# A change to a kernel

A Trainium2 kernel in raw Bass. Each change is traced through the code before it is run; then its result is given, and at the end why.

## The inputs

From the reference program:

~~~python
D_MODEL = 2048
BATCH = 1
SEQ = 256
DEPTH = 2
N_MIXERS = 2
PLE_DIM = 256
D_FF = ((8 * D_MODEL // 3 + 255) // 256) * 256
EPS = 1e-6
GM_WIDTH = D_MODEL
GM_CHUNK = 128
GM_HEAD_DIM = 128
GM_HEADS = GM_WIDTH // GM_HEAD_DIM
S5_WIDTH = D_MODEL
S5_GROUP = 16
S5_GROUPS = S5_WIDTH // S5_GROUP
S5_STATE = 64
DT_MIN = 1e-3
DT_MAX = 1e-1
N_A = (DEPTH + 1) // 2
N_B = DEPTH // 2
kernel_name = "hybrid_gmlp_s5_interleaved_trunk"
~~~

The reference program's inputs, by name, type and shape:

~~~text
x: float32 [1, 256, 2048]
p: float32 [2, 1, 256, 256]
norm_mix: float32 [2, 2048]
norm_ffn: float32 [2, 2048]
norm_ple: float32 [2, 2048]
norm_final: float32 [2048]
gm_w_in: float32 [1, 2048, 4096]
gm_ln_g: float32 [1, 2048]
gm_ln_b: float32 [1, 2048]
gm_w_s: float32 [1, 16, 128, 128]
gm_b_s: float32 [1, 16, 128]
gm_w_out: float32 [1, 2048, 2048]
s5_w_in: float32 [1, 2048, 2048]
s5_a_re: float32 [1, 128, 64]
s5_a_im: float32 [1, 128, 64]
s5_log_dt: float32 [1, 128]
s5_b_re: float32 [1, 128, 64, 16]
s5_b_im: float32 [1, 128, 64, 16]
s5_c_re: float32 [1, 128, 16, 64]
s5_c_im: float32 [1, 128, 16, 64]
s5_d: float32 [1, 2048]
s5_w_out: float32 [1, 2048, 4096]
ffn_w1: float32 [2, 2048, 5632]
ffn_w3: float32 [2, 2048, 5632]
ffn_w2: float32 [2, 5632, 2048]
ple_w_gate: float32 [2, 2048, 2048]
ple_w_proj: float32 [2, 256, 2048]
~~~

## The kernel

This version passes the check below. Parts that the changes do not touch are left out, as marked.

~~~python
import math
from contextlib import ExitStack
import concourse.bass as bass
from concourse import mybir
F32 = mybir.dt.float32
F32R = mybir.dt.float32r
I32 = mybir.dt.int32
ACT = mybir.ActivationFunctionType
ALU = mybir.AluOpType
AX = mybir.AxisListType
P = 128
TOK = 256
D = 2048
KB = D // P
DFF = 5632
NW = 512
QB = NW // P
NT = D // NW
TK = 2
RING = 4
PLE = 256
EPS = 1e-6
HEADS = 16
FA, FB = 6, 5
GROUPS = 128
CH = 16
ST = 64
T = 8
NC = TOK // T
PAIRS = GROUPS // 2
QP = 4
GB = 8
DUOS = KB // 2
DP = 2 * QP
STAGES = [("v", NT, 8), ("us", NT, 8), ("out0", NT, 8),
# ... lines 36 to 38 left out
PROJ_AT = 4
EARLY = [(n, j) for j in range(4) for n in (0, 1)] + [(2, j) for j in range(4)]
EARLY += [(n, j) for j in range(4, 8) for n in (0, 1, 2)]
def plan():
    order = []
    for name, cols, depth in STAGES:
        if name == "out1":
            order += [(name, n, j) for n, j in EARLY]
            order += [(name, n, j) for n in range(3, cols) for j in range(depth)]
        else:
            order += [(name, n, j) for n in range(cols) for j in range(depth)]
    return order
ORDER = plan()
TILES = len(ORDER)
INDEX = {key: t for t, key in enumerate(ORDER)}
DEPTH_OF = {name: depth for name, _, depth in STAGES}
def start(stage, n=0):
    return INDEX[stage, n, 0]
def end(stage, n):
    return INDEX[stage, n, DEPTH_OF[stage] - 1] + 1
def odd_up(stage, n):
    return stage[:2] == "up" and n % 2 == 1
def taken_by_dve(stage, n):
    return stage[:2] in ("dn",) or stage == "out0" or odd_up(stage, n)
COLUMNS = sorted(((end(s, n), s, n) for s, cols, _ in STAGES for n in range(cols)))
ACT_COUNT, Z_COUNT, X_COUNT = {}, {}, {}
# ... lines 65 to 71 left out
BANKS, OWNER = {}, {}
# ... lines 73 to 80 left out
TURN_OF = {key: c for c, key in OWNER.items()}
QUADS = [("x", n, n, 4 * n, 0, None, 4 + 2 * (n % 2)) for n in range(NT)]
def quads(stage, cols, block, row, after, per=1):
    for i, n in enumerate(cols):
        QUADS.append((stage, n, i, block + 4 * i, row, end(stage, n) + after, 4))
# ... lines 86 to 95 left out
FIRST_Q = {}
for i_, q_ in enumerate(QUADS):
    FIRST_Q.setdefault(q_[0], i_)
AFTER = {q_[5]: i_ for i_, q_ in enumerate(QUADS) if q_[5] is not None}
OPERAND = {"v": (0, "x"), "us": (0, "x"), "out0": (16, "us"), "up0a": (0, "out0"), "dn0a": (16, "up0a"),
           "up0b": (0, "out0"), "dn0b": (16, "up0b"), "gate0": (0, "dn0b"), "win": (24, "gate0"), "out1": (0, None),
           "up1a": (24, "out1"), "dn1a": (0, "up1a"), "up1b": (24, "out1"), "dn1b": (0, "up1b"), "gate1": (24, "dn1b")}
RMS = {"v": 0, "us": 0, "up0a": 1, "up0b": 1, "gate0": 2, "win": 3, "up1a": 4, "up1b": 4, "gate1": 5}
BUILD_A = [start("up0a", 2 * b) + 9 for b in range(FA)] + [start("dn0a", n) + 5 for n in range(NT)]
BUILD_A += [start("up0b", 2 * b) + 9 for b in range(FB)] + [start("dn0b") + 5]
BUILD_B = [t + 3 for t in BUILD_A]
CT_AT = [start("out0") + 12 + 4 * r for r in range(4)]
MIX_AT = [start("us", n) + 6 for n in range(NT)]
SET_AT = start("v", 1)
WT_AT = [start("v", 2) + 2, start("v", 2) + 6]
PT1_AT = start("up1a") + 5
W0 = start("win")
UT_AT = [W0 + 8 * n + 8 for n in range(NT)]
INTO_AT = [W0 + 8 * (d // 2) + 14 + d % 2 for d in range(DUOS)]
OUT_AT = [W0 + 8 * (d // 2) + 17 + 2 * (d % 2) for d in range(DUOS - 2)] + [W0 + 42, W0 + 43]
OUT_BANK = [6] * (DUOS - 2) + [4, 4]
YG_AT = [t + 5 for t in OUT_AT]
Y_AT = [t + 8 for t in OUT_AT]
DSET = [0, 1, 2, 0, 1, 0, 1, 0]
def set_before(d):
    return max((e for e in range(d) if DSET[e] == DSET[d]), default=None)
class Chain:
    def __init__(self, eng, sem):
        self.eng, self.sem, self.n = eng, sem, 0
    def __call__(self, ins):
        ins.then_inc(self.sem, 1)
        self.n += 1
        self.eng.wait_ge(self.sem, self.n)
def trunk(nc, x, p, norm_mix, norm_ffn, norm_ple, norm_final, gm_w_in, gm_ln_g, gm_ln_b, gm_w_s, gm_b_s,
# ... lines 130 to 132 left out
    with ctx:
        def sem(name):
            return ctx.enter_context(nc.semaphore(name))
        KBYTE = 1024
        ARENA = 207 * KBYTE
        base = (nc.sbuf_base + 63) // 64 * 64
        arena = ctx.enter_context(nc.sbuf_tensor("arena", [P, ARENA // 4], F32))
        top = [base]
        def place(name, shape, dt=F32, at=None):
            size = 4
            for s in shape[1:]:
                size *= s
            if at is None:
                at = top[0]
                top[0] += (size + 31) // 32 * 32
                assert top[0] <= base + ARENA, name
            return nc.alloc_sbuf_tensor_at(name, shape, dt, offset=at)
        X = place("X", [P, 2, D])
        op_at = top[0]
        OP = place("OP", [P, 40, 2 * TOK], F32R)
        RAW = place("RAW", [P, RING, TK * NW])
        WHI = place("WHI", [P, RING, TK * NW], F32R)
        WLO = place("WLO", [P, RING, TK * NW], F32R)
        s_at = top[0]
        S = place("S", [P, 2, NW])
        Z = place("Z", [P, 2, NW])
        pt_at = top[0]
        PT = place("PT", [P, 2, 2 * TOK], F32R)
        IDENT = place("IDENT", [P, P])
        VEC = place("VEC", [P, 8, KB])
        RC = place("RC", [P, 7, 2])
        ROOT = place("ROOT", [P, 2])
        MS = place("MS", [P, 2])
        MSQ = place("MSQ", [P, 2])
        RHO = place("RHO", [P, PAIRS])
        STAT = place("STAT", [P, 2, 4 * 6])
        MV = place("MV", [P, 2, 2])
        LNR = place("LNR", [P, 2, 1])
        EPSB = place("EPSB", [P, 1])
        BSC = place("BSC", [P, HEADS])
        MASKC = place("MASKC", [P, CH])
        HALF = place("HALF", [P, 2])
# ... lines 175 to 177 left out
        def f_view(name, shape, off, dt=F32):
            size = 4
            for s in shape[1:]:
                size *= s
            assert off * KBYTE + size <= 48 * KBYTE + 512, name
            return place(name, shape, dt, at=f_at + int(off * KBYTE))
        def op_view(name, shape, off, dt=F32):
            return place(name, shape, dt, at=op_at + int(off * KBYTE))
        WN = op_view("WN", [P, HEADS, P], 32)
        NAT = op_view("NAT", [P, P], 40)
        AN = op_view("AN", [PAIRS, 3, P], 41)
        LDN = op_view("LDN", [PAIRS, 2], 43)
        BS = op_view("BS", [HEADS, P], 43.5)
        PN = op_view("PN", [P, 2, PLE], 44)
        IOTA = op_view("IOTA", [P, 3, 32], 46)
        LG = op_view("LG", [P, 2, D], 64)
        V = f_view("V", [P, 2, D], 0)
        WT = f_view("WT", [P, HEADS, P], 16)
        LAMA = f_view("LAMA", [P, 2, PAIRS, T], 24)
        LAMD = f_view("LAMD", [P, 2, PAIRS, T], 28)
        PW = f_view("PW", [P, 18, PAIRS], 32)
        LP = f_view("LP", [P, 2, T + 1, PAIRS], 36.5)
        SCR = f_view("SCR", [P, 4, 4, PAIRS], 41.25)
        FAC = f_view("FAC", [P, 2, PAIRS], 46.5)
        TURN = f_view("TURN", [P, 2, PAIRS], 47)
        SA = f_view("SA", [P, 3, PAIRS], 47.5)
        PI = f_view("PI", [P, PAIRS], 48.25, I32)
        ROT = op_view("ROT", [P, 2, PAIRS, NC], 64)
        CN = f_view("CN", [P, 2, KB, ST], 0)
        CT = f_view("CT", [P, 2, PAIRS, CH], 8)
        RA = f_view("RA", [P, 2, PAIRS // 2, NC // 2], 32)
        RB = f_view("RB", [P, 2, PAIRS // 2, NC // 2], 36)
        ROTP = f_view("ROTP", [P, 5, 2, PAIRS], 42)
        QT = f_view("QT", [P, QP, 2, CH, T], 16)
        DT = f_view("DT", [P, QP, 2, CH, T], 20)
        QS = f_view("QS", [P, QP, 2, P], 32)
        EXP = f_view("EXP", [P, T, CH, T], 36)
        TA = f_view("TA", [P, QP, CH, T], 40)
        TB = f_view("TB", [P, QP, CH, T], 42)
        BBAR = f_view("BBAR", [P, 2, QP, CH], 44)
        BB = f_view("BB", [P, 2, QP, 2 * CH], 44.5)
        DG = f_view("DG", [P, CH, T], 45.5)
        BRAW = f_view("BRAW", [P, 2, QP, CH], 46)
        TQ = [f_view(f"TQ{i}", [P, 2, QP, 2, P], 8 * i) for i in range(2)]
        TD = [f_view(f"TD{i}", [P, 2, QP, 2, P], 16 + 8 * i) for i in range(2)] + [op_view("TD2", [P, 2, QP, 2, P], 8)]
        TKK = [f_view(f"TK{i}", [P, 2, GB, P], 32 + 8 * i) for i in range(2)] + [op_view("TK2", [P, 2, GB, P], 16)]
        TE = [op_view(f"TE{i}", [P, 2, DP, NC], 32 + 2 * i) for i in range(2)]
        CA = op_view("CA", [P, 2, DP * NC], 36)
        CB = op_view("CB", [P, 2, DP * NC], 38)
        CV = op_view("CV", [P, 2, DP * NC], 40)
        SD = [op_view(f"SD{i}", [P, 2, DP, NC], 42 + 2 * i) for i in range(2)]
        RT = [op_view(f"RT{i}", [P, DP, NC], 46 + i) for i in range(2)]
        UC = place("UC", [P, QB, T, NC], at=pt_at)
        UP = [op_view(f"UP{i}", [P, QB, GB, NC], 24 + 4 * i) for i in range(2)]
        YP = [place(f"YP{i}", [P, DP, 2, NC], at=s_at + 2 * KBYTE * i) for i in range(2)]
        YG = [place(f"YG{i}", [P, 2, T, NC], at=s_at + 2 * KBYTE * i) for i in range(2)]
        VAL = f_view("VAL", [P, 2, NW], 0)
        GF = f_view("GF", [P, D], 0)
        ON = f_view("ON", [P, 2, D], 8)
        PS = ctx.enter_context(nc.psum_tensor("PS", [P, 8, NW], F32))
        tabq = nc.dram_tensor("tabq", (KB, P, QP * 2 * P), F32).ap()
        tabd = nc.dram_tensor("tabd", (KB, P, QP * 2 * P), F32).ap()
        tabk = nc.dram_tensor("tabk", (KB, P, T * P), F32).ap()
        tabe = nc.dram_tensor("tabe", (2, P, PAIRS * NC), F32).ap()
        ud = nc.dram_tensor("ud", (NT, QB, P, T * NC), F32).ap()
        yd = nc.dram_tensor("yd", (DUOS, 2 * GB, CH, T, NC), F32).ap()
        raw_in = [sem(f"raw_in{s}") for s in range(RING)]
        hi_ready = sem("hi_ready")
        lo_ready = sem("lo_ready")
        split_used = sem("split_used")
        act_took = sem("act_took")
        z_ready = sem("z_ready")
# ... lines 250 to 310 left out
        up_in = [sem(f"up_in{d}") for d in range(2)]
        in_done = sem("in_done")
        inc_free = sem("inc_free")
        sd_ready = sem("sd_ready")
        out_of = sem("out_of")
        yp_ready = sem("yp_ready")
        yd_in = [sem(f"yd_in{i}") for i in range(2)]
        yg_in = [sem(f"yg_in{i}") for i in range(2)]
        y_hi = sem("y_hi")
        y_ready = sem("y_ready")
        g_in = sem("g_in")
        xg_ready = sem("xg_ready")
        on_v = sem("on_v")
        on_s = sem("on_s")
        out_done = sem("out_done")
        block = ctx.enter_context(nc.Block())
        def acc(stage, n):
            b = BANKS[stage, n]
            return PS[:, b:b + 2, :]
# ... lines 330 to 350 left out
        def _(sp):
            done = [0]
            def load():
                t = done[0]
                w, k, col = weight_of(*ORDER[t])
                if t >= RING:
                    sp.wait_ge(lo_ready, t - (RING - 1))
                sp.dma_start(RAW[:, t % RING, :].rearrange("p (k n) -> p k n", k=TK),
                             w.rearrange("(k p) n -> p k n", p=P)[:, k:k + TK, col:col + NW]).then_inc(raw_in[t % RING], 16)
                done[0] += 1
            def loads_to(t):
                while done[0] <= min(t, TILES - 1):
                    load()
            def load_x(n):
                sp.dma_start(X[:, :, NW * n:NW * n + NW],
                             x[0].rearrange("(h p) d -> p h d", p=P)[:, :, NW * n:NW * n + NW]).then_inc(x_in[n], 16)
# ... lines 367 to 376 left out
            for ri, cw in enumerate((s5_c_re, s5_c_im)):
                sp.dma_start(CN[:, ri, :, :], cw[0].rearrange("(b g) c s -> (g c) b s", g=GB)).then_inc(c_in, 16)
            def load_b(b):
                if b:
                    sp.wait_ge(b_used, b)
                for ri, bw in enumerate((s5_b_re, s5_b_im)):
                    sp.dma_start(BRAW[:, ri, :, :], bw[0].rearrange("(q g) s c -> (g s) q c", g=2)[:, QP * b:QP * b + QP, :]
                                 ).then_inc(b_in, 16)
# ... lines 385 to 407 left out
            def duo(table, d):
                return table[2 * d:2 * d + 2].rearrange("b p n -> p b n")
            def load_tq(d):
                if d >= 2:
                    sp.wait_ge(in_done, d - 1)
                sp.dma_start(TQ[d % 2][:, :, :, :, :].rearrange("p b q r n -> p b (q r n)"), duo(tabq, d)).then_inc(tq_in[d % 2], 16)
            def load_te(d):
                if d >= 2:
                    sp.wait_ge(sd_ready, d - 1)
                sp.dma_start(TE[d % 2][:, :, :, :].rearrange("p r q k -> p r (q k)"),
                             tabe.rearrange("r p n -> p r n")[:, :, DP * NC * d:DP * NC * (d + 1)]).then_inc(te_in[d % 2], 16)
            def load_td(d):
                if set_before(d) is not None:
                    sp.wait_ge(out_of, set_before(d) + 1)
                sp.dma_start(TD[DSET[d]][:, :, :, :, :].rearrange("p b q r n -> p b (q r n)"), duo(tabd, d)).then_inc(td_in[DSET[d]], 16)
            def load_tk(d):
                sp.dma_start(TKK[DSET[d]][:, :, :, :].rearrange("p b g n -> p (b g) n"),
                             tabk[2 * d:2 * d + 2].rearrange("b (g c) (j n) -> (c j) (b g) n", g=GB, j=T)).then_inc(td_in[DSET[d]], 16)
            g0 = start("gate0")
            loads_to(g0 + 10)
# ... lines 428 to 447 left out
            loads_to(W0 + 9)
            sp.wait_ge(split_used, W0)
            load_td(2)
            loads_to(W0 + 12)
# ... lines 452 to 478 left out
        def _(pool):
            step = Chain(pool, pool_chain)
            G_ = nc.gpsimd
# ... lines 482 to 579 left out
            def decay(d):
                G_.tensor_copy(RT[d % 2][:, :, 1:NC],
                               RHO[:, DP * d:DP * d + DP].unsqueeze(2).to_broadcast([P, DP, NC - 1])).then_inc(rt_ready, 1)
            pool.wait_ge(split_used, end("dn0b", NT - 1))
            for i in range(2):
# ... lines 585 to 597 left out
        def _(act):
            A_ = nc.scalar
            done = [0]
            def section():
                t = done[0]
                done[0] += 1
                if t >= TILES:
                    return
                act.wait_ge(raw_in[t % RING], 16 * (t // RING + 1))
                if t >= RING:
                    act.wait_ge(split_used, t - (RING - 1))
                A_.activation(WHI[:, t % RING, :], RAW[:, t % RING, :], ACT.Copy).then_inc(hi_ready, 1)
            def until(t):
                while done[0] < t + RING - 1:
                    section()
            def high(q):
                _, n, _, block_, row, _, bank = QUADS[q]
                for h in range(2):
                    act.wait_ge(turned, 2 * q + h + 1)
                    if row is None:
                        A_.activation(OP[:, block_ + 2 * h:block_ + 2 * h + 2, 0:TOK],
                                      PS[:, bank + h, :].rearrange("p (k t) -> p k t", t=TOK), ACT.Copy).then_inc(operand_hi, 1)
                    else:
                        for m in range(2):
# ... lines 622 to 625 left out
            def quad_of(stage, n, hook):
                q = FIRST_Q[stage] + n
                until(QUADS[q][5] + 1)
                high(q)
            def take(stage, n, dst, func, scaled=True):
                if scaled:
                    act.wait_ge(rc_ready, RMS[stage] + 1)
                act.wait_ge(split_used, end(stage, n))
                for th in range(2):
                    if scaled:
                        last = A_.activation(dst(th), acc(stage, n)[:, th, :], func, scale=RC[:, RMS[stage], th:th + 1])
                    else:
                        last = A_.activation(dst(th), acc(stage, n)[:, th, :], func)
                last.then_inc(act_took, 1)
            in_s = lambda th: S[:, th, :]
            in_z = lambda th: Z[:, th, :]
            def root(i):
                act.wait_ge(ms_ready, i + 1)
                A_.activation(ROOT[:, :], MS[:, :], ACT.Sqrt, bias=EPSB[:, 0:1]).then_inc(root_ready, 1)
            rows = 0
            for v in (norm_mix, norm_ffn, norm_ple, norm_final, s5_d):
# ... lines 647 to 649 left out
            act.wait_ge(vec_turned, 1)
            A_.activation(VEC[:, :, :].rearrange("p v k -> p (v k)"), PS[:, 6, 0:P], ACT.Copy).then_inc(vec_ready, 1)
            act.wait_ge(vec_ready, 1)
            high(0)
# ... lines 654 to 662 left out
            for n in range(NT):
                if n == 1:
                    until(SET_AT + 1)
                    act.wait_ge(set_done, 1)
                    A_.activation(SA[:, :, :], PS[:, 6, 0:3 * PAIRS].rearrange("p (v k) -> p v k", v=3), ACT.Copy)
                    A_.activation(BSC[:, :], PS[:, 6, 3 * PAIRS:3 * PAIRS + HEADS], ACT.Copy).then_inc(p_ready, 1)
                    act.wait_ge(p_turned, 1)
                    A_.activation(PT[:, :, 0:TOK], PS[:, 7, :].rearrange("p (k t) -> p k t", t=TOK), ACT.Copy).then_inc(pt_hi, 1)
                if n == 2:
                    for i in range(2):
                        until(WT_AT[i] + 1)
                        act.wait_ge(wt_done, i + 1)
                        A_.activation(WT[:, 8 * i:8 * i + 8, :].rearrange("p (b h) t -> p b (h t)", b=2),
                                      PS[:, 6:8, :], ACT.Copy).then_inc(wt_ready, 1)
                        if i == 0:
                            act.wait_ge(angle_ready, 1)
                            A_.activation(PW[:, 8:10, :], PW[:, 8:10, :], ACT.Sin).then_inc(sine_ready, 1)
                until(end("v", n))
                take("v", n, lambda th: V[:, th, NW * n:NW * n + NW], ACT.Gelu_apprx_tanh)
            for n in range(NT):
                if n == 0:
                    until(end("v", NT - 1) + 1)
                    act.wait_ge(ln_var, 1)
                    A_.activation(LNR[:, :, :], MV[:, :, 1:2], ACT.Sqrt, bias=EPSB[:, 0:1]).then_inc(ln_root, 1)
                else:
                    quad_of("us", n - 1, 1)
# ... lines 689 to 691 left out
            def turn_c(r):
                until(CT_AT[r] + 1)
                act.wait_ge(ct_done, r + 1)
                for ri in range(2):
                    last = A_.activation(CT[:, ri, 4 * QP * r:4 * QP * (r + 1), :].rearrange("p q c -> p (q c)"),
                                         PS[:, 6, 256 * ri:256 * ri + 256], ACT.Copy, scale=(-1.0 if ri else 1.0))
                last.then_inc(ct_ready, 1)
# ... lines 699 to 709 left out
            def tables(b):
                until(BUILD_A[b] + 1)
                act.wait_ge(qt_done, b + 1)
                if b:
                    act.wait_ge(q_out, 16 * b)
                A_.activation(QS[:, :, :, :].rearrange("p (h q) r n -> p h (q r n)", h=2), PS[:, 6:8, :], ACT.Copy).then_inc(qs_ready, 1)
                until(BUILD_B[b] + 1)
                act.wait_ge(taps_done, b + 1)
# ... lines 718 to 723 left out
            def ups(stage, pairs, first_block=None):
                for i in range(pairs):
                    if i:
                        quad_of(stage, i - 1, 1)
                    until(end(stage, 2 * i))
                    take(stage, 2 * i, in_s, ACT.Silu)
                    if first_block is not None:
                        tables(first_block + i)
                    if stage == "up1a" and i == 0:
                        until(PT1_AT + 1)
                quad_of(stage, pairs - 1, 1)
            def downs(stage, i):
                for n in range(NT):
                    quad_of(stage, n, 1)
                until(end(stage, NT - 1) + 4)
                root(i)
            def gates(stage, i, last=True):
                for n in range(NT):
                    until(end(stage, n))
                    take(stage, n, in_s, ACT.Sigmoid)
                    if last:
                        quad_of(stage, n, 2)
                if last:
                    until(end(stage, NT - 1) + 5)
                    root(i)
# ... lines 749 to 756 left out
            def store_u(n):
                for h in range(2):
                    act.wait_ge(uc_ready, 2 * n + h + 1)
                    act.dma_start(ud[n, 2 * h:2 * h + 2].rearrange("m p n -> p m n"),
                                  UC[:, 2 * h:2 * h + 2, :, :].rearrange("p m j k -> p m (j k)")).then_inc(ud_in[h], 16)
            def spread_u(n):
                if n >= 2:
                    act.wait_ge(out_of, 2 * n - 2)
                for h in range(2):
                    act.wait_ge(ud_in[h], 16 * (n + 1))
                    act.dma_start(UP[n % 2][:, 2 * h:2 * h + 2, :, :].rearrange("p m g k -> p (m g) k"),
                                  ud[n, 2 * h:2 * h + 2].rearrange("m (g c) (j k) -> (c j) (m g) k", g=GB, j=T)).then_inc(up_in[h], 16)
            def take_y(d):
                act.wait_ge(out_of, d + 1)
                if d >= 2:
                    act.wait_ge(y_ready, d - 1)
                for g in range(2):
                    last = A_.activation(YP[d % 2][:, :, g, :], PS[:, OUT_BANK[d] + g, 0:DP * NC].rearrange("p (q k) -> p q k", k=NC),
                                         ACT.Gelu_apprx_tanh)
                last.then_inc(yp_ready, 1)
                act.wait_ge(yp_ready, d + 1)
                act.dma_start(yd[d].rearrange("g c i k -> (c i) g k"), YP[d % 2][:, :, :, :].rearrange("p q g k -> p (q g) k")).then_inc(yd_in[d % 2], 16)
            def gather_y(d):
                act.wait_ge(yd_in[d % 2], 16 * (d // 2 + 1))
                act.dma_start(YG[d % 2][:, :, :, :].rearrange("p b i k -> p b (i k)"),
                              yd[d].rearrange("(b g) c i k -> (g c) b (i k)", b=2)).then_inc(yg_in[d % 2], 16)
            def y_high(d):
                act.wait_ge(yg_in[d % 2], 16 * (d // 2 + 1))
                A_.activation(OP[:, 2 * d:2 * d + 2, 0:TOK].rearrange("p b (k i) -> p b k i", i=T),
                              YG[d % 2][:, :, :, :].rearrange("p b i k -> p b k i"), ACT.Copy).then_inc(y_hi, 1)
            for g in range(5, 62):
                until(W0 + g)
                for n in range(NT):
                    if W0 + g == end("win", n):
                        if n:
                            act.wait_ge(ut_done, 2 * n)
                        take("win", n, in_z, ACT.Copy)
                    if W0 + g == UT_AT[n] + 2:
                        store_u(n)
                    if W0 + g == UT_AT[n] + 4:
                        spread_u(n)
                for d in range(DUOS):
                    if W0 + g == Y_AT[d]:
                        y_high(d)
                    if W0 + g == OUT_AT[d] + 1:
                        take_y(d)
                    if W0 + g == YG_AT[d]:
                        gather_y(d)
                if W0 + g == end("out1", 0):
                    act.wait_ge(in_done, DUOS)
                    take("out1", 0, lambda th: VAL[:, th, :], ACT.Copy, scaled=False)
                if W0 + g == end("out1", 1):
                    take("out1", 1, in_s, ACT.Sigmoid, scaled=False)
                if W0 + g == end("out1", 2):
                    act.wait_ge(z_ready, Z_COUNT["out1", 1])
                    take("out1", 2, lambda th: VAL[:, th, :], ACT.Copy, scaled=False)
            quad_of("out1", 0, 2)
            for n in range(1, NT):
                if n > 1:
                    until(end("out1", 2 * n))
                    take("out1", 2 * n, lambda th: VAL[:, th, :], ACT.Copy, scaled=False)
                until(end("out1", 2 * n + 1))
                take("out1", 2 * n + 1, in_s, ACT.Sigmoid, scaled=False)
                quad_of("out1", n, 2)
            until(end("out1", 2 * NT - 1) + 5)
            root(4)
            until(PT1_AT + 1)
            act.wait_ge(p_turned, 2)
            A_.activation(PT[:, :, 0:TOK], PS[:, 7, :].rearrange("p (k t) -> p k t", t=TOK), ACT.Copy).then_inc(pt_hi, 1)
            ups("up1a", FA)
            ups("up1b", FB)
            downs("dn1b", 5)
            gates("gate1", 6, last=False)
            root(6)
            act.wait_ge(rc_ready, 7)
            act.wait_ge(xg_ready, NT - 1)
            A_.activation(ON[:, 1, 0:3 * NW], ON[:, 1, 0:3 * NW], ACT.Copy, scale=RC[:, 6, 1:2]).then_inc(on_s, 1)
        @block.vector
        def _(dve):
            step = Chain(dve, dve_chain)
            V_ = nc.vector
            done = [0]
            def section():
                t = done[0]
                done[0] += 1
                if t >= TILES:
                    return
                dve.wait_ge(hi_ready, t + 1)
                V_.tensor_tensor(WLO[:, t % RING, :], RAW[:, t % RING, :], WHI[:, t % RING, :].bitcast(F32),
                                 ALU.subtract).then_inc(lo_ready, 1)
            def until(t):
                while done[0] < t + RING - 1:
                    section()
# ... lines 850 to 865 left out
            def quad_of(stage, n, hook):
                q = FIRST_Q[stage] + n
                until(QUADS[q][5] + 2)
                low(q)
            def stats(n, src):
                for th in range(2):
                    last = V_.bn_stats(STAT[:, th, 6 * n:6 * n + 6], src[:, th, NW * n:NW * n + NW])
                step(last)
            def moments():
                V_.bn_aggr(MV[:, 0, :], STAT[:, 0, :])
                step(V_.bn_aggr(MV[:, 1, :], STAT[:, 1, :]))
                step(V_.tensor_tensor(MSQ[:, :], MV[:, :, 0], MV[:, :, 0], ALU.mult))
                V_.tensor_tensor(MS[:, :], MSQ[:, :], MV[:, :, 1], ALU.add).then_inc(ms_ready, 1)
            def reciprocal(i):
                dve.wait_ge(root_ready, i + 1)
                V_.reciprocal(RC[:, i, :], ROOT[:, :]).then_inc(rc_ready, 1)
# ... lines 882 to 916 left out
            def v_stats(n):
                dve.wait_ge(act_took, ACT_COUNT["v", n])
                stats(n, V)
            def pause():
                section()
                if stats_of_v[0] < NT - 1 and done[0] >= end("v", stats_of_v[0]) + RING:
                    v_stats(stats_of_v[0])
                    stats_of_v[0] += 1
            def pause_until(t):
                while done[0] < t + RING - 1:
                    pause()
# ... lines 928 to 932 left out
            W = lambda i: PW[:, i, :]
            LOG2E, MAGIC = 1.4426950408889634, 12582912.0
            def tt(o, a, b, op):
                step(V_.tensor_tensor(o, a, b, op))
            def ts(o, a, s1, s2, op0, op1):
                step(V_.tensor_scalar(o, a, s1, s2, op0, op1))
            def stt(o, a, s, b, op0, op1):
                step(V_.scalar_tensor_tensor(o, a, s, b, op0, op1))
# ... lines 941 to 1009 left out
            def product(out_re, out_im, x_re, x_im, y_re, y_im, sc):
                V_.tensor_tensor(sc[0], x_re, y_re, ALU.mult)
                V_.tensor_tensor(sc[1], x_im, y_im, ALU.mult)
                V_.tensor_tensor(sc[2], x_re, y_im, ALU.mult)
                tt(sc[3], x_im, y_re, ALU.mult)
                V_.tensor_tensor(out_re, sc[0], sc[1], ALU.subtract)
                tt(out_im, sc[2], sc[3], ALU.add)
# ... lines 1017 to 1056 left out
            def add_acc(stage, n):
                until(end(stage, n))
                dve.wait_ge(split_used, end(stage, n))
                xq = X[:, :, NW * n:NW * n + NW]
                V_.tensor_tensor(xq, xq, acc(stage, n), ALU.add).then_inc(x_ready, 1)
            def residuals(stage, i):
                for n in range(NT):
                    add_acc(stage, n)
                    section()
                    dve.wait_ge(x_ready, X_COUNT[stage, n])
                    stats(n, X)
                    quad_of(stage, n, 1)
                moments()
                until(end(stage, NT - 1) + 6)
                reciprocal(i)
# ... lines 1072 to 1087 left out
            def gated(stage, n, other):
                dve.wait_ge(act_took, ACT_COUNT[stage, n])
                V_.tensor_tensor(Z[:, :, :], S[:, :, :], other, ALU.mult).then_inc(z_ready, 1)
                dve.wait_ge(z_ready, Z_COUNT[stage, n])
                c = n // 2 if stage == "out1" else n
                xq = X[:, :, NW * c:NW * c + NW]
                V_.tensor_tensor(xq, xq, Z[:, :, :], ALU.add).then_inc(x_ready, 1)
                section()
                dve.wait_ge(x_ready, X_COUNT[stage, n])
                stats(c, X)
            def gates(stage, i):
                for n in range(NT):
                    until(end(stage, n))
                    gated(stage, n, PS[:, 6:8, :])
                    quad_of(stage, n, 2)
                moments()
                until(end(stage, NT - 1) + 7)
                reciprocal(i)
# ... lines 1106 to 1111 left out
            def u_chunks(n):
                for h in range(2):
                    dve.wait_ge(ut_done, 2 * n + h + 1)
                    if n:
                        dve.wait_ge(ud_in[h], 16 * n)
                    V_.tensor_copy(UC[:, 2 * h:2 * h + 2, :, :], PS[:, 6 + h, :].rearrange("p (m k j) -> p m j k", m=2, j=T)
                                   ).then_inc(uc_ready, 1)
            def scan(d):
                flat = lambda x_: x_.rearrange("p q k -> p (q k)")
                cos, sin = flat(TE[d % 2][:, 0, :, :]), flat(TE[d % 2][:, 1, :, :])
                both = lambda x_: x_.unsqueeze(1).to_broadcast([P, 2, DP * NC])
                inc = PS[:, 4 + d % 2, :].rearrange("p (r n) -> p r n", r=2)
                dve.wait_ge(te_in[d % 2], 16 * (d // 2 + 1))
                dve.wait_ge(in_done, d + 1)
                V_.tensor_tensor(CA[:, :, :], inc, both(cos), ALU.mult)
                V_.tensor_tensor(CB[:, :, :], inc, both(sin), ALU.mult).then_inc(inc_free, 1)
                dve.wait_ge(inc_free, d + 1)
                V_.tensor_tensor(CV[:, 0, :], CA[:, 0, :], CB[:, 1, :], ALU.add)
                step(V_.tensor_tensor(CV[:, 1, :], CA[:, 1, :], CB[:, 0, :], ALU.subtract))
                dve.wait_ge(rt_ready, d + 1)
                for ri in range(2):
                    last = V_.tensor_tensor_scan(CB[:, ri, :], flat(RT[d % 2][:, :, :]), CV[:, ri, :], 0.0, ALU.mult, ALU.add)
                last.then_inc(rt_used, 1)
                dve.wait_ge(rt_used, d + 1)
                V_.tensor_tensor(CV[:, :, :], CB[:, :, :], both(cos), ALU.mult)
                step(V_.tensor_tensor(CA[:, :, :], CB[:, :, :], both(sin), ALU.mult))
                if d >= 2:
                    dve.wait_ge(out_of, d - 1)
                part = lambda x_, ri: x_[:, ri, :].rearrange("p (q k) -> p q k", k=NC)[:, :, 0:NC - 1]
                V_.tensor_tensor(SD[d % 2][:, 0, :, 1:NC], part(CV, 0), part(CA, 1), ALU.subtract)
                V_.tensor_tensor(SD[d % 2][:, 1, :, 1:NC], part(CV, 1), part(CA, 0), ALU.add).then_inc(sd_ready, 1)
                dve.wait_ge(sd_ready, d + 1)
            def y_low(d):
                dve.wait_ge(y_hi, d + 1)
                V_.tensor_tensor(OP[:, 2 * d:2 * d + 2, TOK:2 * TOK].rearrange("p b (k i) -> p b k i", i=T),
                                 YG[d % 2][:, :, :, :].rearrange("p b i k -> p b k i"),
                                 OP[:, 2 * d:2 * d + 2, 0:TOK].bitcast(F32).rearrange("p b (k i) -> p b k i", i=T),
                                 ALU.subtract).then_inc(y_ready, 1)
            dve.wait_ge(core_ready, 1)
            for g in range(7, 62):
                until(W0 + g)
                for n in range(NT):
                    if W0 + g == UT_AT[n] + 1:
                        u_chunks(n)
                for d in range(DUOS):
                    if W0 + g == INTO_AT[d] + 1:
                        scan(d)
                    if W0 + g == Y_AT[d] + 1:
                        y_low(d)
                if W0 + g == end("out1", 1):
                    gated("out1", 1, VAL[:, :, :])
            quad_of("out1", 0, 2)
            for n in range(1, NT):
                until(end("out1", 2 * n + 1))
                gated("out1", 2 * n + 1, VAL[:, :, :])
                quad_of("out1", n, 2)
# ... lines 1168 to 1186 left out
            V_.tensor_scalar(ON[:, 0, 0:3 * NW], ON[:, 0, 0:3 * NW], RC[:, 6, 0:1], None, ALU.mult).then_inc(on_v, 1)
            f = slice(3 * NW, D)
            for th in range(2):
                last = V_.scalar_tensor_tensor(ON[:, th, f], X[:, th, f], RC[:, 6, th:th + 1], GF[:, f], ALU.mult, ALU.mult)
            last.then_inc(on_v, 1)
        @block.tensor
        def _(pe):
            T_ = nc.tensor
            def tile(t, dst, block_, first, last_one):
                slot = t % RING
                pe.wait_ge(lo_ready, t + 1)
                for kk in range(TK):
                    f = slice(NW * kk, NW * kk + NW)
                    for th in range(2):
                        hi = OP_of(block_ + kk)[:, P * th:P * th + P]
                        lo = OP_of(block_ + kk)[:, TOK + P * th:TOK + P * th + P]
                        begin, finish = first and kk == 0, last_one and kk == TK - 1
                        T_.matmul(dst[:, th, :], hi, WHI[:, slot, f], start=begin, stop=False)
                        T_.matmul(dst[:, th, :], hi, WLO[:, slot, f], start=False, stop=False)
                        last = T_.matmul(dst[:, th, :], lo, WHI[:, slot, f], start=False, stop=finish)
                last.then_inc(split_used, 1)
            def OP_of(k):
                return PT[:, k - 100, :] if k >= 100 else OP[:, k, :]
            def turn(q):
# ... lines 1211 to 1217 left out
                else:
                    pe.wait_ge(operand_ready, 2 * q)
                    if stage == "out1":
                        pe.wait_ge(yp_ready, DUOS)
                    if row is None:
                        pe.wait_ge(z_ready, Z_COUNT[stage, n])
# ... lines 1224 to 1232 left out
            def free(stage, n):
                c = TURN_OF.get((stage, n))
                if c is None or c < 2:
                    return
                s, m = OWNER[c - 2]
                if not taken_by_dve(s, m):
                    pe.wait_ge(act_took, ACT_COUNT[s, m])
                elif odd_up(s, m):
                    pe.wait_ge(z_ready, Z_COUNT[s, m])
                else:
                    pe.wait_ge(x_ready, X_COUNT[s, m])
            def set_up():
                pe.wait_ge(operand_ready, 8)
                pe.wait_ge(s5_in, 64)
                pe.wait_ge(ldt_spread, 1)
                for i in range(3):
                    T_.transpose(PS[:, 6, PAIRS * i:PAIRS * i + PAIRS], AN[:, i, :], IDENT[0:PAIRS, 0:PAIRS])
                T_.transpose(PS[:, 6, 3 * PAIRS:3 * PAIRS + HEADS], BS[:, :], IDENT[0:HEADS, 0:HEADS]).then_inc(set_done, 1)
            def turn_p(layer):
                pe.wait_ge(p1_in if layer else p_in, 16)
                if layer:
                    pe.wait_ge(act_took, ACT_COUNT["out1", 2])
                for f in range(2):
                    for th in range(2):
                        at = TOK * f + P * th
                        last = T_.transpose(PS[:, 7, at:at + P], PN[:, th, P * f:P * f + P], IDENT[:, :])
                last.then_inc(p_turned, 1)
            def turn_ws(i):
                if i == 0:
                    pe.wait_ge(ws_masked, 1)
                    pe.wait_ge(pt_ready, 1)
                    pe.wait_ge(p_ready, 1)
                else:
                    pe.wait_ge(wt_ready, i)
                for h in range(8):
                    last = T_.transpose(PS[:, 6 + h // 4, P * (h % 4):P * (h % 4) + P], WN[:, 8 * i + h, :], IDENT[:, :])
                last.then_inc(wt_done, 1)
            def mix(n):
                pe.wait_ge(v_ready, n + 1)
                if n == 0:
                    pe.wait_ge(wt_ready, 2)
                else:
                    pe.wait_ge(z_ready, Z_COUNT["us", n - 1])
                for th in range(2):
                    for m in range(QB):
                        h = QB * n + m
                        last = T_.matmul(PS[:, 6 + th, P * m:P * m + P], WT[:, h, :], V[:, th, P * h:P * h + P], start=True, stop=True)
                last.then_inc(mixed, 1)
# ... lines 1281 to 1294 left out
            def turn_tables(b):
                pe.wait_ge(q_ready, b + 1)
                if b:
                    pe.wait_ge(exp_ready, b)
                else:
                    pe.wait_ge(ct_ready, 4)
                for i in range(2 * QP):
                    last = T_.transpose(PS[:, 6 + i // 4, P * (i % 4):P * (i % 4) + P],
                                        QT[:, i // 2, i % 2, :, :].rearrange("p c j -> p (c j)"), IDENT[:, :])
                last.then_inc(qt_done, 1)
            def taps(b):
                pe.wait_ge(d_ready, b + 1)
                pe.wait_ge(qs_ready, b + 1)
                T_.matmul(PS[:, 6, 0:P], IDENT[:, :], DG[:, :, :].rearrange("p c j -> p (c j)"), start=True, stop=False)
                for k in range(QP):
                    for ri in range(2):
                        last = T_.matmul(PS[32 * k:32 * k + 32, 6, 0:P], BB[:, ri, k, :],
                                         DT[:, k, ri, :, :].rearrange("p c j -> p (c j)"), start=False, stop=(ri == 1))
                last.then_inc(taps_done, 1)
            def hooks(t):
                if t in AFTER:
                    turn(AFTER[t])
# ... lines 1317 to 1341 left out
            pe.wait_ge(vec_in, 16 * 5)
            T_.transpose(PS[:, 6, 0:P], NAT[:, :], IDENT[:, :]).then_inc(vec_turned, 1)
            turn(0)
            def prologue(t):
                if t in (0, 1, 3):
                    turn({0: 1, 1: 2, 3: 3}[t])
# ... lines 1348 to 1366 left out
            def build(t):
                for b in range(KB):
                    if t == BUILD_A[b]:
                        turn_tables(b)
                    if t == BUILD_B[b]:
                        taps(b)
# ... lines 1373 to 1378 left out
            def turn_u(n):
                pe.wait_ge(act_took, ACT_COUNT["win", n])
                if n == 0:
                    pe.wait_ge(z_ready, Z_COUNT["gate0", NT - 1])
                else:
                    pe.wait_ge(yp_ready, 2 * n - 2)
                for m in range(QB):
                    for th in range(2):
                        at = TOK * (m % 2) + P * th
                        last = T_.transpose(PS[:, 6 + m // 2, at:at + P], Z[:, th, P * m:P * m + P], IDENT[:, :])
                    if m % 2:
                        last.then_inc(ut_done, 1)
            def into_states(d):
# ... lines 1392 to 1394 left out
                if d >= 2:
                    pe.wait_ge(inc_free, d - 1)
                for bl in range(2):
                    for q in range(QP):
                        for ri in range(2):
                            for g in range(2):
                                at = DP * NC * ri + NC * (QP * bl + q)
                                last = T_.matmul(PS[ST * g:ST * g + ST, 4 + i, at:at + NC], TQ[i][:, bl, q, ri, ST * g:ST * g + ST],
                                                 UP[n % 2][:, 2 * i + bl, 2 * q + g, :], start=True, stop=True)
                last.then_inc(in_done, 1)
            def out_of_states(d):
                n, i, tab = d // 2, d % 2, DSET[d]
                pe.wait_ge(td_in[tab], 32 * (DSET[:d].count(tab) + 1))
                pe.wait_ge(sd_ready, d + 1)
                if d:
                    pe.wait_ge(yp_ready, d)
                pe.wait_ge(uc_ready, 2 * min(n + 2, NT))
                if OUT_BANK[d] == 4:
                    pe.wait_ge(inc_free, DUOS)
                bank = OUT_BANK[d]
                for bl in range(2):
                    for q in range(QP):
                        for g in range(2):
                            at = NC * (QP * bl + q)
                            T_.matmul(PS[:, bank + g, at:at + NC], TKK[tab][:, bl, 2 * q + g, :], UP[n % 2][:, 2 * i + bl, 2 * q + g, :],
                                      start=(at == 0), stop=False, skip_group_check=True)
                for bl in range(2):
                    for q in range(QP):
                        for ri in range(2):
                            for g in range(2):
                                at = NC * (QP * bl + q)
                                half = slice(ST * g, ST * g + ST)
                                last = T_.matmul(PS[:, bank + g, at:at + NC], TD[tab][half, bl, q, ri, :], SD[i][half, ri, QP * bl + q, :],
                                                 start=False, stop=(ri == 1), skip_group_check=True)
                last.then_inc(out_of, 1)
            for t in range(W0, INDEX["out1", 2, 7] + 1):
                stage, n, j = ORDER[t]
                if j == 0:
                    free(stage, n)
                    if (stage, n) == ("out1", 2):
                        pe.wait_ge(yp_ready, DUOS - 2)
                if n == 0 and stage == "win":
                    pe.wait_ge(operand_ready, 2 * FIRST_Q["gate0"] + j + 1)
                if n == 0 and stage == "out1":
                    pe.wait_ge(y_ready, j + 1)
                tile(t, acc(stage, n), OPERAND[stage][0] + TK * j, j == 0, j == 7)
                if t in AFTER:
                    turn(AFTER[t])
                for m in range(NT):
                    if t == UT_AT[m]:
                        turn_u(m)
                for d in range(DUOS):
                    if t == INTO_AT[d]:
                        into_states(d)
                    if t == OUT_AT[d]:
                        out_of_states(d)
            for n in range(3, 2 * NT):
# ... lines 1452 to 1456 left out
            def second_p(t):
                if t == PT1_AT:
                    turn_p(1)
# ... lines 1460 to 1462 left out
INPUTS = ["x", "p", "norm_mix", "norm_ffn", "norm_ple", "norm_final", "gm_w_in", "gm_ln_g", "gm_ln_b", "gm_w_s", "gm_b_s",
          "gm_w_out", "s5_w_in", "s5_a_re", "s5_a_im", "s5_log_dt", "s5_b_re", "s5_b_im", "s5_c_re", "s5_c_im", "s5_d",
          "s5_w_out", "ffn_w1", "ffn_w3", "ffn_w2", "ple_w_gate", "ple_w_proj"]
def kernel(**inputs):
    import numpy as np
    import concourse.bacc as bacc
    from concourse.bass_utils import run_bass_kernel_spmd
    nc = bacc.Bacc("TRN2", target_bir_lowering=False, num_devices=1)
    arrays, args = {}, []
    for name in INPUTS:
        a = np.ascontiguousarray(inputs[name])
        arrays[f"in_{name}"] = a
        args.append(nc.dram_tensor(f"in_{name}", a.shape, mybir.dt.from_np(a.dtype), kind="ExternalInput").ap())
    args.append(nc.dram_tensor("out", (1, TOK, D), F32, kind="ExternalOutput").ap())
# ... lines 1477 to 1479 left out
~~~

## The check

Each version is built for the chip and then run in the instruction-level simulator with its race detector on. The run must end, and the outputs must be finite and agree with the reference within bounds. A version can fail by a data race, a semaphore race, a deadlock, NaN or inf, wrong values, a read of memory that it has not written, or a refusal by the build. The simulator fills memory that was never written with NaN and refuses most reads of bytes that still belong to an earlier tile.

## Change 1, to the kernel above

~~~diff
--- before.py
+++ after.py
@@ -114,8 +114,7 @@
 INTO_AT = [W0 + 8 * (d // 2) + 14 + d % 2 for d in range(DUOS)]
 OUT_AT = [W0 + 8 * (d // 2) + 17 + 2 * (d % 2) for d in range(DUOS - 2)] + [W0 + 42, W0 + 43]
 OUT_BANK = [6] * (DUOS - 2) + [4, 4]
-YG_AT = [t + 5 for t in OUT_AT]
-Y_AT = [t + 8 for t in OUT_AT]
+Y_AT = [t + 3 for t in OUT_AT]
 DSET = [0, 1, 2, 0, 1, 0, 1, 0]
 def set_before(d):
     return max((e for e in range(d) if DSET[e] == DSET[d]), default=None)
@@ -229,8 +228,8 @@
         RT = [op_view(f"RT{i}", [P, DP, NC], 46 + i) for i in range(2)]
         UC = place("UC", [P, QB, T, NC], at=pt_at)
         UP = [op_view(f"UP{i}", [P, QB, GB, NC], 24 + 4 * i) for i in range(2)]
-        YP = [place(f"YP{i}", [P, DP, 2, NC], at=s_at + 2 * KBYTE * i) for i in range(2)]
-        YG = [place(f"YG{i}", [P, 2, T, NC], at=s_at + 2 * KBYTE * i) for i in range(2)]
+        YP = place("YP", [P, 2, T, 2, CH], at=s_at)
+        YG = place("YG", [P, 2, T, NC], at=s_at + 2 * KBYTE)
         VAL = f_view("VAL", [P, 2, NW], 0)
         GF = f_view("GF", [P, D], 0)
         ON = f_view("ON", [P, 2, D], 8)
@@ -240,7 +239,6 @@
         tabk = nc.dram_tensor("tabk", (KB, P, T * P), F32).ap()
         tabe = nc.dram_tensor("tabe", (2, P, PAIRS * NC), F32).ap()
         ud = nc.dram_tensor("ud", (NT, QB, P, T * NC), F32).ap()
-        yd = nc.dram_tensor("yd", (DUOS, 2 * GB, CH, T, NC), F32).ap()
         raw_in = [sem(f"raw_in{s}") for s in range(RING)]
         hi_ready = sem("hi_ready")
         lo_ready = sem("lo_ready")
@@ -314,8 +312,7 @@
         sd_ready = sem("sd_ready")
         out_of = sem("out_of")
         yp_ready = sem("yp_ready")
-        yd_in = [sem(f"yd_in{i}") for i in range(2)]
-        yg_in = [sem(f"yg_in{i}") for i in range(2)]
+        yg_ready = sem("yg_ready")
         y_hi = sem("y_hi")
         y_ready = sem("y_ready")
         g_in = sem("g_in")
@@ -768,22 +765,17 @@
                                   ud[n, 2 * h:2 * h + 2].rearrange("m (g c) (j k) -> (c j) (m g) k", g=GB, j=T)).then_inc(up_in[h], 16)
             def take_y(d):
                 act.wait_ge(out_of, d + 1)
-                if d >= 2:
-                    act.wait_ge(y_ready, d - 1)
+                if d:
+                    act.wait_ge(yg_ready, d)
                 for g in range(2):
-                    last = A_.activation(YP[d % 2][:, :, g, :], PS[:, OUT_BANK[d] + g, 0:DP * NC].rearrange("p (q k) -> p q k", k=NC),
+                    last = A_.activation(YP[:, :, :, g, :].rearrange("p b i c -> p b c i"),
+                                         PS[:, OUT_BANK[d] + g, 0:2 * P].rearrange("p (b c i) -> p b c i", b=2, i=T),
                                          ACT.Gelu_apprx_tanh)
                 last.then_inc(yp_ready, 1)
-                act.wait_ge(yp_ready, d + 1)
-                act.dma_start(yd[d].rearrange("g c i k -> (c i) g k"), YP[d % 2][:, :, :, :].rearrange("p q g k -> p (q g) k")).then_inc(yd_in[d % 2], 16)
-            def gather_y(d):
-                act.wait_ge(yd_in[d % 2], 16 * (d // 2 + 1))
-                act.dma_start(YG[d % 2][:, :, :, :].rearrange("p b i k -> p b (i k)"),
-                              yd[d].rearrange("(b g) c i k -> (g c) b (i k)", b=2)).then_inc(yg_in[d % 2], 16)
             def y_high(d):
-                act.wait_ge(yg_in[d % 2], 16 * (d // 2 + 1))
+                act.wait_ge(yg_ready, d + 1)
                 A_.activation(OP[:, 2 * d:2 * d + 2, 0:TOK].rearrange("p b (k i) -> p b k i", i=T),
-                              YG[d % 2][:, :, :, :].rearrange("p b i k -> p b k i"), ACT.Copy).then_inc(y_hi, 1)
+                              YG[:, :, :, :].rearrange("p b i k -> p b k i"), ACT.Copy).then_inc(y_hi, 1)
             for g in range(5, 62):
                 until(W0 + g)
                 for n in range(NT):
@@ -800,8 +792,6 @@
                         y_high(d)
                     if W0 + g == OUT_AT[d] + 1:
                         take_y(d)
-                    if W0 + g == YG_AT[d]:
-                        gather_y(d)
                 if W0 + g == end("out1", 0):
                     act.wait_ge(in_done, DUOS)
                     take("out1", 0, lambda th: VAL[:, th, :], ACT.Copy, scaled=False)
@@ -1141,10 +1131,16 @@
                 V_.tensor_tensor(SD[d % 2][:, 0, :, 1:NC], part(CV, 0), part(CA, 1), ALU.subtract)
                 V_.tensor_tensor(SD[d % 2][:, 1, :, 1:NC], part(CV, 1), part(CA, 0), ALU.add).then_inc(sd_ready, 1)
                 dve.wait_ge(sd_ready, d + 1)
+            def turn_y(d):
+                dve.wait_ge(yp_ready, d + 1)
+                if d:
+                    dve.wait_ge(y_ready, d)
+                V_.transpose(YG[:, :, :, :].rearrange("p b i k -> p (b i k)"),
+                             YP[:, :, :, :, :].rearrange("p b i g c -> p (b i g c)")).then_inc(yg_ready, 1)
             def y_low(d):
                 dve.wait_ge(y_hi, d + 1)
                 V_.tensor_tensor(OP[:, 2 * d:2 * d + 2, TOK:2 * TOK].rearrange("p b (k i) -> p b k i", i=T),
-                                 YG[d % 2][:, :, :, :].rearrange("p b i k -> p b k i"),
+                                 YG[:, :, :, :].rearrange("p b i k -> p b k i"),
                                  OP[:, 2 * d:2 * d + 2, 0:TOK].bitcast(F32).rearrange("p b (k i) -> p b k i", i=T),
                                  ALU.subtract).then_inc(y_ready, 1)
             dve.wait_ge(core_ready, 1)
@@ -1158,6 +1154,8 @@
                         scan(d)
                     if W0 + g == Y_AT[d] + 1:
                         y_low(d)
+                    if W0 + g == OUT_AT[d] + 2:
+                        turn_y(d)
                 if W0 + g == end("out1", 1):
                     gated("out1", 1, VAL[:, :, :])
             quad_of("out1", 0, 2)
@@ -1413,19 +1411,19 @@
                     pe.wait_ge(inc_free, DUOS)
                 bank = OUT_BANK[d]
                 for bl in range(2):
-                    for q in range(QP):
-                        for g in range(2):
-                            at = NC * (QP * bl + q)
-                            T_.matmul(PS[:, bank + g, at:at + NC], TKK[tab][:, bl, 2 * q + g, :], UP[n % 2][:, 2 * i + bl, 2 * q + g, :],
-                                      start=(at == 0), stop=False, skip_group_check=True)
+                    f = slice(P * bl, P * bl + P)
+                    for g in range(2):
+                        for q in range(QP):
+                            T_.matmul(PS[NC * q:NC * q + NC, bank + g, f], UP[n % 2][:, 2 * i + bl, 2 * q + g, :],
+                                      TKK[tab][:, bl, 2 * q + g, :], start=(bl == 0), stop=False, skip_group_check=True)
                 for bl in range(2):
-                    for q in range(QP):
-                        for ri in range(2):
+                    f = slice(P * bl, P * bl + P)
+                    for ri in range(2):
+                        for q in range(QP):
                             for g in range(2):
-                                at = NC * (QP * bl + q)
                                 half = slice(ST * g, ST * g + ST)
-                                last = T_.matmul(PS[:, bank + g, at:at + NC], TD[tab][half, bl, q, ri, :], SD[i][half, ri, QP * bl + q, :],
-                                                 start=False, stop=(ri == 1), skip_group_check=True)
+                                last = T_.matmul(PS[NC * q:NC * q + NC, bank + g, f], SD[i][half, ri, QP * bl + q, :],
+                                                 TD[tab][half, bl, q, ri, :], start=False, stop=(ri == 1), skip_group_check=True)
                 last.then_inc(out_of, 1)
             for t in range(W0, INDEX["out1", 2, 7] + 1):
                 stage, n, j = ORDER[t]
~~~

### Trace

1. The hunks, in order.
 - Schedule: `YG_AT` goes; `Y_AT` moves from `OUT_AT + 8` to `OUT_AT + 3`.
 - Placement: `YP` and `YG` become single buffers at `s_at` and `s_at + 2 KiB`.
 - DRAM: `yd` goes.
 - Semaphores: `yd_in`, `yg_in` go; `yg_ready` arrives.
 - ACT: `take_y` writes one `YP` in (b, i, g, c) order and waits on `yg_ready`; `gather_y` goes; `y_high` waits on `yg_ready` and reads the single `YG`.
 - ACT loop: the `gather_y` hook goes.
 - DVE: new `turn_y` transposes `YP` to `YG`; `y_low` reads the single `YG`.
 - DVE loop: `turn_y` hook at `OUT_AT[d] + 2`, after `y_low` within one d.
 - PE: `out_of_states` swaps stationary and moving operands, and writes partitions 32q of banks `bank + g`.

2. Schedule offsets relative to W0. `OUT_AT` is 17, 19, 25, 27, 33, 35, 42, 43. New `Y_AT` is 20, 22, 28, 30, 36, 38, 45, 46. `take_y` on ACT runs at 18, 20, 26, 28, 34, 36, 43, 44. `turn_y` on DVE runs at 19, 21, 27, 29, 35, 37, 44, 45. `y_high` on ACT runs at `Y_AT`, and `y_low` on DVE at 21, 23, 29, 31, 37, 39, 46, 47.

3. Placement. `S` is [P, 2, 512] fp32, 4096 bytes. `YP` is 2·8·2·16·4 = 2048 bytes and `YG` is 2·8·32·4 = 2048 bytes, so both fit in `S` and no longer overlap each other. Can the sigmoid of `out1` column 1 overwrite live y data? `take("out1", 1, in_s, ...)` waits for `split_used` at `end("out1", 1)`. The PE tile (0, 7) before that waits `y_ready` ≥ 8, so every `y_low` would have ended. At the front, `take_y(0)` waits `out_of`, which follows `sd_ready` from DVE's scan, itself after DVE's printed gate work on `S`. Both ends hold.

4. The `out_of_states` operands. With lhsT `UP` [128, 32] and rhs `TKK` [128, 128], the result is [32 k, 128 (c i)]. It goes to `PS[NC * q:NC * q + NC, bank + g, f]`, with starts 0, 32, 64, 96 and columns 0..127 or 128..255. `start=(bl == 0)` is issued once for each bank × quadrant; by the Trainium skill's PSUM page, that clears the bits over the whole bank in that quadrant. The bl=1 matmuls then find clear bits and overwrite, and the TD matmuls add. Thus no start erases a finished partial sum. In the TD part, rows 0..63 go with bank + 0 and rows 64..127 with bank + 1, so the two row tiles never share a bank. The `td_in`, `sd_ready`, `yp_ready`, `uc_ready` and `inc_free` waits remain.

5. Is the data order right after the 32×32 transpose? PSUM partition 32q + k holds free (b, c, i). `take_y` permutes it into `YP[p, b, i, g, c]`, whose rows are 16 blocks of 32 values (g c). Transposing each block independently gives partition 32q + 16g + c and free (b, i, k). The old gather put group 2q + g, channel c, on partition 16(2q + g) + c, the same number. `YG` is [P, 2, T, NC], also the same. Input and output of the transpose are SBUF, 512 fp32 elements per partition, both dimensions multiples of 32.

6. `YP` reuse. `take_y(d)` waits `yg_ready` ≥ d, incremented by `turn_y(d-1)`, the only reader of `YP`. For d=1, ACT at 20 needs `turn_y(0)` on DVE at 19, which needs `yp_ready` ≥ 1 from ACT at 18. For d=7, ACT at 44 needs `turn_y(6)` on DVE at 44, which needs `yp_ready` ≥ 7 from ACT at 43. These steps can be satisfied; the old DMA waits left with their DMAs.

7. `YG` reuse. `turn_y(d)` runs `if d: dve.wait_ge(y_ready, d)`. The printed increment is at the end of `y_low`: `ALU.subtract).then_inc(y_ready, 1)`, on the same DVE stream. Does each `y_low(d-1)` come before `turn_y(d)` in that stream?
 - d=1: `turn_y(1)` at 21 needs `y_ready` 1; `y_low(0)` is also at 21, but the loop reaches d=0 first. It precedes.
 - d=2: 27 against `y_low(1)` at 23. It precedes.
 - d=3: 29 against 29, lower d first. It precedes.
 - d=4: 35 against 31; d=5: 37 against 37, lower d first; d=6: 44 against 39. All precede.
 - d=7: `turn_y(7)` at OUT_AT[7] + 2 = 45 needs `y_ready` ≥ 7. `y_low(6)`, the seventh increment, is at Y_AT[6] + 1 = 46. It comes after.

8. Can anything else raise `y_ready` to 7? At DVE's g = 45, `y_low(0)` to `y_low(5)` have been issued, giving 6. Other printed uses of `y_ready` are PE waits: `pe.wait_ge(y_ready, j + 1)` counts exactly one increment per duo, so an extra source would break that meaning. Hence DVE stops at the wait in `turn_y(7)`, and the instruction that would release it lies behind that wait on the in-order DVE stream.

9. What the other engines do then. ACT at 45 issues `y_high(6)`, which needs `yg_ready` ≥ 7 from `turn_y(6)` and completes. ACT at 46 has `y_high(7)`, which waits `yg_ready` ≥ 8 and stops. PE may run tiles whose splits are already made, but DVE makes no more of them; tile `out1` (0, 6) would also need `y_ready` 7. No engine can continue to the end. Nothing here depends on timing: the last two `OUT_AT` values differ by 1, while each earlier pair differs by at least 2.

10. Remaining places. The reads of `YG` by `y_high` wait for `yg_ready` d + 1, and `y_low` for `y_hi` d + 1, so duos 0 to 6 have ordered accesses up to the stop. `into_states` is partly left out, but its printed `inc_free` and `in_done` lines do not touch `y_ready`.

11. Weighing. No race, layout error or illegal operand was established in the printed code before duo 7. The same-engine wait for an increment issued later occurs on every schedule. The forecast is a hang at `turn_y(7)`, with `y_ready` stuck at 6. The residual doubt is a build refusal of the 64-row by 32-column matmul tiles or of the fp32 vector transpose, which the printed lines do not suggest.

Verdict before the run: it deadlocks (chance of passing: 3 in 100).

### Result

The version deadlocked.

~~~text
DeadlockException: Deadlock detected!
simulate(): machine quiescent with 53 timeline(s) still parked — deadlock:
  core 0 I-1237: parked on SemWait { wait: SyncWait { sync_type: semaphore, id: 105, ant_name: Some("lo_ready"), wait_mode: sem_ge_imm, wait_value: Some(445), wait_reg: None }, receive_overhead_ns: 0 }
  core 0 I-15939: parked on SemWait { wait: SyncWait { sync_type: semaphore, id: 105, ant_name: Some("lo_ready"), wait_mode: sem_ge_imm, wait_value: Some(445), wait_reg: None }, receive_overhead_ns: 29 }
~~~

## Trying a fix

Step 7 found this: `turn_y(7)` awaits `y_ready` 7 from the later `y_low(6)`. The two printed waiters for `lo_ready` 445 starve behind the stopped DVE; with `W0` likely 396, its count ends at W0 + 48 = 444. Moving only the last `turn_y` hook supplies the order.

~~~diff
--- before.py
+++ after.py
@@ -1155,5 +1155,5 @@
                     if W0 + g == Y_AT[d] + 1:
                         y_low(d)
-                    if W0 + g == OUT_AT[d] + 2:
+                    if W0 + g == OUT_AT[d] + 2 + (d == DUOS - 1):
                         turn_y(d)
                 if W0 + g == end("out1", 1):
~~~

At g = 46 the DVE loop reaches `y_low(6)` for duo 6 first, then `turn_y(7)`; `y_low(7)` follows at 47. `y_high(7)` on ACT at 46 waits for that transpose, but `until(W0 + 46)` has already issued the splits DVE needs. No buffer or count changes. The remaining risk is a wrong value or race in the new matmul layout that the hang hid. Chance of passing: 85 in 100.

The patched version passed the check.

The run confirms that with the last hook at W0 + 46 the check ends in agreement with the reference; the patched version was not run on a chip. The patch cures the fault: `dve.wait_ge(y_ready, d)` stays and is now met. It places only the duo 7 transpose one step later, keeping the single buffers and the on-chip turn. `W0` as 396 remains a guess at left-out stage lines.

## Why change 1 failed

A wait is met only if its increment can be issued without passing that wait. The Trainium skill's PSUM page calls VectorE's queue strict FIFO, so a DVE wait that only a later DVE increment can meet never ends; a chip would hang too (not run). Before the change, `y_ready` guarded the two-deep `YP` from ACT, in `take_y`, with `y_ready` ≥ d - 1; the printed DVE lines had no wait on `y_ready`.

The trace in hindsight. The forecast was right. Step 7 decided it by comparing `turn_y(7)` at 45 with `y_low(6)` at 46, and step 8 fixed the count at 6. Step 8 inferred the single increment source partly past left-out lines; the deadlock and the patched version agree with it. Step 9 foresaw DVE making no more splits, which matches the parked `lo_ready` waits. Step 11's doubt about a refusal of the narrow matmul tiles or the fp32 transpose is settled for the build and simulator by the patched version, which keeps both.

To carry over. When an engine waits for a semaphore that it raises itself, as can happen when a double buffer becomes single, list each round's wait and increment in that engine's issue order, especially where a schedule table's spacing shrinks.
